# A change to a kernel

A Trainium2 kernel in Tile. Each change is traced through the code before it is run; then its result is given, and at the end why.

## The inputs

From the reference program:

~~~python
D_MODEL = 2048
BATCH = 1
SEQ = 256
DEPTH = 1
EPS = 1e-6
GLA_HEADS = 8
GLA_DV = D_MODEL // 2 // GLA_HEADS
GLA_DK = GLA_DV // 2
GLA_GATE_RANK = 16
GLA_GATE_NORMALIZER = 16.0
GLA_CHUNK = 64
MOBA_HEADS = 8
MOBA_HEAD_DIM = D_MODEL // 2 // MOBA_HEADS
MOBA_BLOCK = 256
MOBA_TOPK = 3
MOBA_QCHUNK = 32
ROPE_THETA = 500000.0
ROPE_DIMS = MOBA_HEAD_DIM // 4
PEER_HEADS = 8
PEER_N_KEYS = 128
PEER_N_EXPERTS = PEER_N_KEYS * PEER_N_KEYS
PEER_QUERY_DIM = 256
PEER_TOPK = 16
PEER_TOKEN_CHUNK = 128
IN_SPLITS = (GLA_HEADS * GLA_DK, GLA_HEADS * GLA_DK, GLA_HEADS * GLA_DV, GLA_HEADS * GLA_DV, GLA_GATE_RANK,
             MOBA_HEADS * MOBA_HEAD_DIM, MOBA_HEADS * MOBA_HEAD_DIM, MOBA_HEADS * MOBA_HEAD_DIM)
IN_WIDTH = sum(IN_SPLITS)
MIX_WIDTH = GLA_HEADS * GLA_DV + MOBA_HEADS * MOBA_HEAD_DIM
kernel_name = "hybrid_gla_moba_peer_adaln"
_drawn_inputs = setup_inputs
def setup_inputs(seed: int = 0) -> dict:
    key = jax.random.key(seed)
    ks = jax.random.split(key, 16)
    D = D_MODEL
    nrm = lambda k, shape, s: jax.random.normal(k, shape, jnp.float32) * s
    return {
        "x": nrm(ks[0], (BATCH, SEQ, D), 1.0),
        "c": nrm(ks[1], (BATCH, D), 1.0),
        "positions": jnp.broadcast_to(jnp.arange(SEQ, dtype=jnp.int32)[None, :], (BATCH, SEQ)),
        "w_ada": nrm(ks[2], (D, 6 * D), 0.5 * D ** -0.5),
        "b_ada": nrm(ks[3], (6 * D,), 0.01),
        "norm1_g": 1.0 + nrm(ks[4], (D,), 0.02),
        "w_in": nrm(ks[5], (D, IN_WIDTH), D ** -0.5),
        "gla_w_a2": nrm(ks[6], (GLA_GATE_RANK, GLA_HEADS * GLA_DK), GLA_GATE_RANK ** -0.5),
        "gla_b_a": nrm(ks[7], (GLA_HEADS * GLA_DK,), 0.1),
        "gla_norm_g": 1.0 + nrm(ks[8], (GLA_DV,), 0.02),
        "moba_q_norm_g": 1.0 + nrm(ks[9], (MOBA_HEAD_DIM,), 0.02),
        "moba_k_norm_g": 1.0 + nrm(ks[10], (MOBA_HEAD_DIM,), 0.02),
        "w_out": nrm(ks[11], (MIX_WIDTH, D), MIX_WIDTH ** -0.5),
        "norm2_g": 1.0 + nrm(ks[12], (D,), 0.02),
        "peer_w_q": nrm(ks[13], (D, PEER_HEADS * PEER_QUERY_DIM), D ** -0.5),
        "peer_sub_keys": nrm(ks[14], (PEER_HEADS, 2, PEER_N_KEYS, PEER_QUERY_DIM // 2), (PEER_QUERY_DIM // 2) ** -0.5),
        "peer_u": nrm(jax.random.fold_in(ks[15], 0), (PEER_N_EXPERTS, D), D ** -0.5),
        "peer_v": nrm(jax.random.fold_in(ks[15], 1), (PEER_N_EXPERTS, D), 1.0),
    }
def setup_inputs(seed=0):
    import zlib
    import numpy as np
    out = dict(_drawn_inputs(seed))
    spreads = {}
    factors = {'norm1_g': 3.979,
     'gla_b_a': 3.576,
     'gla_norm_g': 16.518,
     'moba_q_norm_g': 23.573,
     'moba_k_norm_g': 8.0,
     'norm2_g': 8.0}
    for name, (base, spread) in spreads.items():
        noise = np.random.default_rng([zlib.crc32(name.encode()), seed]).standard_normal(out[name].shape)
        drawn = base * np.exp(spread * noise) if base else spread * noise
        out[name] = __import__('jax').numpy.asarray(drawn.astype(out[name].dtype))
    for name, factor in factors.items():
        out[name] = (out[name] * factor).astype(out[name].dtype)
    return out
~~~

## The kernel

This version passes the check below. Parts that the changes do not touch are left out, as marked.

~~~python
import math
from contextlib import ExitStack
import numpy as np
import concourse.bass as bass
import concourse.tile as tile
from concourse import mybir
from concourse._compat import with_exitstack
F32 = mybir.dt.float32
F32R = mybir.dt.float32r
F16 = mybir.dt.float16
I32 = mybir.dt.int32
U32 = mybir.dt.uint32
AF = mybir.ActivationFunctionType
OP = mybir.AluOpType
AX = mybir.AxisListType
PSUM = bass.MemoryType.PSUM
D = 2048
T = 256
KB = D // 128
# ... lines 20 to 26 left out
def _pieces(value, bits, n):
    out, rest = [], value
    for _ in range(n - 1):
# ... lines 30 to 32 left out
        out.append(p)
        rest -= p
    out.append(float(np.float32(rest)))
    return out
@with_exitstack
def hybrid_layer(ctx, tc, x, c, pos, w_ada, b_cols, n1g, w_in, w_ga, wa2, ba, gla_g, q_g, k_g,
                 w_out, n2g, w_q, keys, u, v, out, dbg=None):
# ... lines 40 to 46 stand in the diff
            nc.sync.dma_start(out=dbg[name], in_=ap)
    def const(shape, dtype, name):
        return consts.tile(shape, dtype, name=name)
    ccol = const([128, KB], F32, "ccol")
    nc.sync.dma_start(out=ccol, in_=c)
    jp = const([128, 128], F32, "jp")
    G.iota(jp, pattern=[[1, 128]], base=0, channel_multiplier=-1, allow_small_or_imprecise_dtypes=True)
    ident = const([128, 128], F32, "ident")
    V.tensor_scalar(ident, jp, 0.0, None, op0=OP.is_equal)
# ... lines 56 to 58 left out
    G.iota(io128, pattern=[[1, 128]], base=0, channel_multiplier=0, allow_small_or_imprecise_dtypes=True)
    io16 = const([128, 16], F32, "io16")
    G.iota(io16, pattern=[[1, 16]], base=0, channel_multiplier=0, allow_small_or_imprecise_dtypes=True)
    nhalf = const([128, 16], F32, "nhalf")
    V.memset(nhalf, -0.5)
    bcol = const([128, 96], F32, "bcol")
    nc.sync.dma_start(out=bcol, in_=b_cols)
    ncol = const([128, 2, KB], F32, "ncol")
    nc.sync.dma_start(out=ncol[:, 0], in_=n1g)
    nc.sync.dma_start(out=ncol[:, 1], in_=n2g)
    mod = const([128, 96], F32, "mod")
# ... lines 70 to 77 stand in the diff
        r = pool.tile([128, n], F32, name=tag, tag=tag)
        G.tensor_scalar(r, ss, 1.0 / width, EPS, op0=OP.mult, op1=OP.add)
        G.tensor_tensor(r, r, nhalf[:, :n], op=OP.pow)
        return r
    def mm3(ps, lh, ll, rh, rl, start, stop):
        P.matmul(ps, lh, rh, start=start, stop=False)
        P.matmul(ps, lh, rl, start=False, stop=False)
        P.matmul(ps, ll, rh, start=False, stop=stop)
    sc = const([128, KB], F32, "sc")
    S.activation(sc, ccol, AF.Exp, scale=-1.0)
# ... lines 88 to 97 stand in the diff
                if kb == 0:
                    V.tensor_scalar(acc, w, sc[:, 0:1], None, op0=OP.mult)
                else:
                    V.scalar_tensor_tensor(acc, w, sc[:, kb:kb + 1], acc, op0=OP.mult, op1=OP.add)
        ps = psum.tile([128, 512], F32, name="ada_ps", tag=tag, bufs=1)
        for k in range(4):
            P.matmul(ps[:, k:k + 1], acc[:, 128 * k:128 * (k + 1)], ones[:, 0:1], start=True, stop=True)
        V.tensor_tensor(mod[:, 4 * ch:4 * ch + 4], ps[:, 0:4], bcol[:, 4 * ch:4 * ch + 4], op=OP.add)
    def split(raw, hlp, eng):
        parts = []
        for hf in range(2):
            t = hlp.tile([128, 2, 1024], F32R, name="hl")
            r = raw[:, 1024 * hf:1024 * (hf + 1)]
            S.activation(t[:, 0], r, AF.Copy)
            eng.tensor_tensor(t[:, 1], r, t[:, 0].bitcast(F32), op=OP.subtract)
            parts.append(t)
        return parts
    def modulated(q, zT4, which):
        full = w4([128, 4, T], "full")
        for k in range(4):
            kb = 4 * q + k
            V.tensor_scalar(full[:, k], zT4[:, k], acol[:, which, kb:kb + 1],
                            mod[:, 48 * which + kb:48 * which + kb + 1], op0=OP.mult, op1=OP.add)
        t = hTp.tile([128, 2, 4, T], F32R, name="hT")
        S.activation(t[:, 0], full, AF.Copy)
        V.tensor_tensor(t[:, 1], full, t[:, 0].bitcast(F32), op=OP.subtract)
        return t
    def a_cols(which, q):
# ... lines 126 to 138 stand in the diff
        return psA.tile([128, 512], F32, name=name, tag="mm", bufs=3)
    def tp_ps(name="tp"):
        return psA.tile([128, 512], F32, name=name, tag="tp", bufs=2)
    def at_ps(name="at"):
# ... lines 143 to 176 stand in the diff
    glag = c1.tile([128, 128], F32, name="glag")
    S.dma_start(out=glag, in_=bass.AP(tensor=gla_g.tensor, offset=gla_g.offset, ap=[[0, 128], [1, 128]]))
# ... lines 179 to 185 stand in the diff
    low = c1.tile([128, 128], F32, name="low")
    V.tensor_scalar(low, jp, 0.0, 0.0625, op0=OP.is_ge, op1=OP.mult)
    V.memset(low[0:64, 64:128], 0.0)
# ... lines 189 to 197 stand in the diff
    V.memset(chunk_of[64:128, 1:2], 0.0625)
    cs = c1.tile([128, 2, 2, 16], F32, name="cs")
    freq = c1.tile([128, 16], F32, name="freq")
    fr = np.power(np.float32(500000.0), -np.arange(16, dtype=np.float32) * np.float32(2.0 / 32))
    for i in range(16):
        G.memset(freq[:, i:i + 1], float(fr[i]))
    posf = c1.tile([128, 2], F32, name="posf")
    V.tensor_copy(posf, posi)
    ang = c1.tile([128, 2, 2, 16], F32, name="ang")
    for tt in range(2):
        G.tensor_scalar(ang[:, tt, 1], freq, posf[:, tt:tt + 1], None, op0=OP.mult)
    kk = c1.tile([128, 2, 2, 16], F32, name="kk")
    magic = 1.5 * 2.0 ** 23
    def reduce_by(a, k, period, bits, n):
        V.tensor_scalar(k, a, 1.0 / period, magic, op0=OP.mult, op1=OP.add)
        V.tensor_scalar(k, k, magic, None, op0=OP.subtract)
        for p in _pieces(period, bits, n):
            V.scalar_tensor_tensor(a, k, -p, a, op0=OP.mult, op1=OP.add)
    reduce_by(ang[:, :, 1], kk[:, :, 1], 2 * math.pi * 4096, 7, 4)
    reduce_by(ang[:, :, 1], kk[:, :, 1], 2 * math.pi, 10, 3)
    V.tensor_scalar(ang[:, :, 0], ang[:, :, 1], math.pi / 2, None, op0=OP.add)
# ... lines 219 to 249 stand in the diff
            sq = w4([128, 8, 128], "sq")
            S.activation(sq, s3, AF.Square)
            ss = wk.tile([128, 8], F32, name="ss8")
            V.tensor_reduce(ss, sq, AX.X, OP.add)
            r = rstd_of(wk, ss, 8, 128, "rs8")
            qn = w4([128, 8, 128], "qn")
            V.tensor_tensor(qn, s3, r[:, :, None].to_broadcast([128, 8, 128]), op=OP.mult)
            G.tensor_tensor(qn, qn, qkg[:, i:i + 1, :].to_broadcast([128, 8, 128]), op=OP.mult)
            cos = cs[:, tt, 0:1, :].to_broadcast([128, 8, 16])
            sin = cs[:, tt, 1:2, :].to_broadcast([128, 8, 16])
            rt = w2([128, 4, 8, 16], "rt")
            V.tensor_tensor(rt[:, 0], qn[:, :, 0:16], cos, op=OP.mult)
            V.tensor_tensor(rt[:, 1], qn[:, :, 16:32], sin, op=OP.mult)
            V.tensor_tensor(rt[:, 2], qn[:, :, 16:32], cos, op=OP.mult)
            V.tensor_tensor(rt[:, 3], qn[:, :, 0:16], sin, op=OP.mult)
            V.tensor_tensor(qn[:, :, 0:16], rt[:, 0], rt[:, 1], op=OP.subtract)
            V.tensor_tensor(qn[:, :, 16:32], rt[:, 2], rt[:, 3], op=OP.add)
            d3 = dst.rearrange("p (h t) -> p h t", h=8)
            for h4 in range(2):
                ps = tp_ps()
                for h in range(4):
                    P.transpose(ps[:, 128 * h:128 * (h + 1)], qn[:, 4 * h4 + h], ident)
                S.activation(d3[:, 4 * h4:4 * h4 + 4, 128 * tt:128 * (tt + 1)],
                             ps.rearrange("p (h t) -> p h t", h=4), AF.Copy)
    mixm = [hTp.tile([128, 2, 4, T], F32R, name="mixm", tag="hT") for _ in range(2)]
    scale = 128.0 ** -0.5
    for tt in range(2):
        nk = tt + 1
        for h2 in range(0, 8, 4 // nk):
            nh = 4 // nk
            ps = at_ps()
            for h in range(nh):
                P.matmul(ps[:, 128 * nk * h:128 * nk * (h + 1)], qT[:, 256 * (h2 + h) + 128 * tt:256 * (h2 + h) + 128 * (tt + 1)],
                         kT[:, 256 * (h2 + h):256 * (h2 + h) + 128 * nk], start=True, stop=True)
            sm = w2([128, nh, 128 * nk], "sm")
            ps3 = ps.rearrange("p (h k) -> p h k", h=nh)
            if nk == 2:
                S.activation(sm[:, :, 0:128], ps3[:, :, 0:128], AF.Copy, scale=scale)
            V.scalar_tensor_tensor(sm[:, :, 128 * tt:], ps3[:, :, 128 * tt:], scale,
                                   cmask[:, None, :].to_broadcast([128, nh, 128]), op0=OP.mult, op1=OP.add)
            mx = wk.tile([128, nh], F32, name="mx")
            V.tensor_reduce(mx, sm, AX.X, OP.max, negate=True)
            den = wk.tile([128, nh], F32, name="den")
            for h in range(nh):
                S.activation(sm[:, h], sm[:, h], AF.Exp, bias=mx[:, h:h + 1], accum_out=den[:, h:h + 1])
            V.reciprocal(den, den)
            V.tensor_tensor(sm, sm, den[:, :, None].to_broadcast([128, nh, 128 * nk]), op=OP.mult)
            pt = tp_ps()
            for h in range(nh):
                for kt in range(nk):
                    P.transpose(pt[:, 128 * (nk * h + kt):128 * (nk * h + kt + 1)], sm[:, h, 128 * kt:128 * (kt + 1)], ident)
            pT = w2([128, 512], "pT")
            S.activation(pT, pt, AF.Copy)
            po = at_ps()
            for h in range(nh):
                for kt in range(nk):
                    P.matmul(po[:, 128 * h:128 * (h + 1)], mv[:, 1024 * kt + 128 * (h2 + h):1024 * kt + 128 * (h2 + h + 1)],
                             pT[:, 128 * (nk * h + kt):128 * (nk * h + kt + 1)], start=kt == 0, stop=kt == nk - 1)
            mt = mixm[h2 // 4]
            po3 = po[:, 0:128 * nh].rearrange("p (h t) -> p h t", h=nh)
# ... lines 310 to 337 stand in the diff
    for tt in range(2):
        ge, gT = big("ge"), big("gT")
        la, qd, kd, ku = (ge[:, 512 * i:512 * (i + 1)] for i in range(4))
        qdT, kdT = gT[:, 0:512], gT[:, 512:1024]
        pz = at_ps("pz")
        P.matmul(pz, gaT[0:17, 128 * tt:128 * (tt + 1)], wa2t[0:17], start=True, stop=True)
        S.activation(ku, pz, AF.Abs)
        S.activation(ku, ku, AF.Exp, scale=-1.0)
        S.activation(ku, ku, AF.Ln, bias=1.0)
        V.scalar_tensor_tensor(la, pz, 0.0, ku, op0=OP.min, op1=OP.subtract)
        pb = at_ps("pb")
        P.matmul(pb, low, la, start=True, stop=True)
        S.activation(qd, pb, AF.Exp)
        S.activation(kd, pb, AF.Exp, scale=-1.0)
        pu = at_ps("pu")
        P.matmul(pu, upp, la, start=True, stop=True)
# ... lines 354 to 360 left out
        V.scalar_tensor_tensor(qd, gq_, 0.125, qd, op0=OP.mult, op1=OP.mult)
        V.tensor_tensor(kd, gk_, kd, op=OP.mult)
        V.tensor_tensor(ku, gk_, ku, op=OP.mult)
        for src, dst in ((qd, qdT), (kd, kdT)):
            ps = tp_ps()
            for hp in range(4):
                P.transpose(ps[:, 128 * hp:128 * (hp + 1)], src[:, 128 * hp:128 * (hp + 1)], ident)
            V.tensor_copy(dst, ps)
        po = []
        for par in range(2):
            pa = at_ps("pa")
            rows = slice(64 * par, 64 * par + 64)
            for h in range(4):
                cols = slice(128 * h, 128 * (h + 1))
# ... lines 375 to 381 stand in the diff
        before = []
        for cc in range(2):
            trow = slice(64 * cc, 64 * (cc + 1))
            before.append(state)
            if tt == 1 and cc == 1:
                break
            pup = at_ps("pup")
            for hh in range(8):
                rows = slice(64 * (hh % 2), 64 * (hh % 2) + 64)
                P.matmul(pup[rows, 128 * (hh // 2):128 * (hh // 2 + 1)], ku[trow, 64 * hh:64 * (hh + 1)],
                         vt[trow, 128 * hh:128 * (hh + 1)], start=True, stop=True)
            new = w2([128, 512], "state")
            for hp in range(4):
                hs = slice(128 * hp, 128 * (hp + 1))
# ... lines 396 to 398 left out
        for hh in range(8):
# ... lines 400 to 404 left out
            am = gT[:, 1024 + 512 * par + 128 * slot:1024 + 512 * par + 128 * (slot + 1)]
# ... lines 406 to 408 left out
        S.activation(sg, g3, AF.Exp, scale=-1.0)
        V.tensor_scalar(sg, sg, 1.0, None, op0=OP.add)
        V.reciprocal(sg, sg)
        G.tensor_tensor(sg, sg, g3, op=OP.mult)
        sq = w4([128, 8, 128], "sq")
# ... lines 414 to 417 left out
        ss = wk.tile([128, 8], F32, name="ss8")
        V.tensor_reduce(ss, sq, AX.X, OP.add)
        r = rstd_of(wk, ss, 8, 128, "rs8")
        V.tensor_tensor(oo, oo, r[:, :, None].to_broadcast([128, 8, 128]), op=OP.mult)
        G.tensor_tensor(oo, oo, glag[:, None, :].to_broadcast([128, 8, 128]), op=OP.mult)
        V.tensor_tensor(oo, oo, sg, op=OP.mult)
        for h4 in range(2):
            ps = tp_ps()
            for h in range(4):
                P.transpose(ps[:, 128 * h:128 * (h + 1)], oo[:, 4 * h4 + h], ident)
            p3 = ps.rearrange("p (h t) -> p h t", h=4)
# ... lines 429 to 438 stand in the diff
        for k in range(4):
            V.tensor_scalar(dg[:, 128 * k:128 * (k + 1)], ident, mod[:, 32 + 4 * q + k:33 + 4 * q + k], None, op0=OP.mult)
        ps = tp_ps("g1")
        P.matmul(ps, ones, dg, start=True, stop=True)
# ... lines 443 to 449 stand in the diff
            if half == 0:
                xr = []
                for tt in range(2):
                    xc = w2([128, 512], "xr")
# ... lines 454 to 460 stand in the diff
                        for tt in range(2):
                            ts, rs = slice(128 * tt, 128 * (tt + 1)), slice(512 * k, 512 * (k + 1))
                            mm3(pss[tt], mix[kb // 4][:, 0, kb % 4, ts], mix[kb // 4][:, 1, kb % 4, ts],
                                parts[hf][:, 0, rs], parts[hf][:, 1, rs], kb == 0, kb == 7)
            for tt in range(2):
                t = x2[tt][:, ns]
                if half == 0:
                    V.tensor_tensor(t, pss[tt], gate1[:, ns], op=OP.mult)
                    G.tensor_tensor(t, t, xr[tt], op=OP.add)
                else:
                    m = w2([128, 512], "mixed")
# ... lines 472 to 479 stand in the diff
    for tt in range(2):
        ss = wk.tile([128, 1], F32, name="ss")
        V.tensor_reduce(ss, ssx[:, tt], AX.X, OP.add)
        r = rstd_of(wk, ss, 1, D, "rs")
        z = big("z2")
        S.activation(z, x2[tt], AF.Copy, scale=r)
        zs.append(z)
    h2 = []
    for q in range(4):
        a_cols(1, q)
        pss = []
        zT4 = w4([128, 4, T], "zT4")
        for k2 in range(2):
            ps = tp_ps()
            for k in range(2):
                for tt in range(2):
                    kb = 4 * q + 2 * k2 + k
# ... lines 497 to 499 left out
    if dbg:
        for tt in range(2):
            dump(f"x2_{tt}", x2[tt])
        for q in range(4):
            dump(f"h2_{q}", h2[q].bitcast(F32))
    idx = const([128, 2, T], F16, "idx")
    ghl = const([128, T, 2], F16, "ghl")
    selt = big("sel")
    sel = selt[:, 0:768].rearrange("p (a b c) -> p a b c", a=2, b=3)
    tv = [selt[:, 1024 + 128 * tt:1152 + 128 * tt].rearrange("p (h k) -> p h k", h=8) for tt in range(2)]
    for h in range(8):
# ... lines 511 to 517 stand in the diff
                cs_ = slice(128 * (kb % 8), 128 * (kb % 8 + 1))
                hq = h2[kb // 4]
                mm3(pq[:, 0:T], pt_[:, 0, cs_], pt_[:, 1, cs_], hq[:, 0, kb % 4], hq[:, 1, kb % 4], kb == 0, kb == KB - 1)
            S.activation(qt[:, cc], pq[:, 0:T], AF.Copy)
        for tt in range(2):
            ps = at_ps("sps")
            for cc in range(2):
                P.matmul(ps[:, 128 * cc:128 * (cc + 1)], qt[:, cc, 128 * tt:128 * (tt + 1)],
                         ktile[:, 128 * (2 * h + cc):128 * (2 * h + cc + 1)], start=True, stop=True)
            tk = w4([128, 4, 256], "tk")
# ... lines 528 to 564 left out
    for tt in range(2):
# ... lines 566 to 568 left out
        den = wk.tile([128, 8], F32, name="ss8")
        V.tensor_reduce(den, ex, AX.X, OP.add)
        V.reciprocal(den, den)
        V.tensor_tensor(sel[:, tt, 2].rearrange("p (h k) -> p h k", h=8), ex,
                        den[:, :, None].to_broadcast([128, 8, 16]), op=OP.mult)
        ps = tp_ps("selT")
        for i in range(3):
            P.transpose(ps[:, 128 * i:128 * (i + 1)], sel[:, tt, i], ident)
        ts = slice(128 * tt, 128 * (tt + 1))
        V.tensor_copy(idx[:, :, ts], ps[:, 0:256].rearrange("p (c t) -> p c t", c=2))
        V.tensor_scalar(ghl[:, ts, 0], ps[:, 256:384], GATE_SCALE, None, op0=OP.mult)
        V.scalar_tensor_tensor(ghl[:, ts, 1], ps[:, 256:384], GATE_SCALE, ghl[:, ts, 0], op0=OP.mult, op1=OP.subtract)
# ... lines 581 to 593 stand in the diff
            cs_ = slice(128 * (kb % 8), 128 * (kb % 8 + 1))
            hq = h2[kb // 4]
            mm3(pa[:, 0:T], pt_[:, 0, cs_], pt_[:, 1, cs_], hq[:, 0, kb % 4], hq[:, 1, kb % 4], kb == 0, kb == KB - 1)
        g = gelp.tile([128, T], F32, name="gel")
        S.activation(g, pa[:, 0:T], AF.Gelu)
        return g
    def g_chunk(gt, grp, ch):
        t0 = 16 * ch
        pg = psU.tile([128, 16, 2, GJ], F32, name="pg", tag="rot")
        eqj = dk.tile([128, 16, GJ], F16, name="eqj")
# ... lines 604 to 616 left out
        V.tensor_reduce(gt[:, :, t0:t0 + 16], pg.rearrange("p t s j -> p j t s"), AX.X, OP.add)
    gate2_todo = [20, 21, 22, 23]
    gel, gts = {}, {}
    for j in range(min(AHEAD - 1, NJ)):
        gel[j] = u_block(j)
    gts[0] = gp.tile([128, GJ, T], F32, name="G")
    for ch in range(16):
        g_chunk(gts[0], 0, ch)
    pout, acc = {}, {}
# ... lines 626 to 639 stand in the diff
        wt = dk.tile([128, 2, T], F32R, name="wt")
        S.activation(wt[:, 0], wf, AF.Copy)
        V.tensor_tensor(wt[:, 1], wf, wt[:, 0].bitcast(F32), op=OP.subtract)
        for n, tt in order:
            if (n, tt) in pout:
                ps, st, sp = pout[n, tt], j == 0, j == NJ - 1
            else:
                ps, st, sp = psU.tile([128, 512], F32, name="rot", tag="rot"), True, True
            pt_ = parts[n // 2]
            rs, ts = slice(512 * (n % 2), 512 * (n % 2 + 1)), slice(128 * tt, 128 * (tt + 1))
            mm3(ps, wt[:, 0, ts], wt[:, 1, ts], pt_[:, 0, rs], pt_[:, 1, rs], st, sp)
            if (n, tt) in acc:
                if j == 0:
                    V.tensor_copy(acc[n, tt], ps)
                else:
                    V.tensor_tensor(acc[n, tt], acc[n, tt], ps, op=OP.add)
        if grp + 1 < NJ // GJ:
            if j % GJ == 0:
# ... lines 658 to 664 stand in the diff
        for k in range(4):
            V.tensor_scalar(dg[:, 128 * k:128 * (k + 1)], ident, mod[:, 80 + 4 * q + k:81 + 4 * q + k], None, op0=OP.mult)
        ps = psU.tile([128, 512], F32, name="g2", tag="rot")
        P.matmul(ps, ones, dg, start=True, stop=True)
        S.activation(gate2[:, 512 * q:512 * (q + 1)], ps, AF.Copy)
    fin = gp.tile([128, 2, 2048], F32, name="fin", tag="G")
    for n, tt in order:
        ns = slice(512 * n, 512 * (n + 1))
        f = fin[:, tt, ns]
        V.tensor_tensor(f, acc[n, tt] if (n, tt) in acc else pout[n, tt], gate2[:, ns], op=OP.mult)
        V.tensor_tensor(f, f, x2[tt][:, ns], op=OP.add)
        nc.sync.dma_start(out=out[128 * tt:128 * (tt + 1), ns], in_=f)
def layout(inputs):
    a = {k: np.asarray(v) for k, v in inputs.items()}
    cc = np.ascontiguousarray
    cols = lambda t: cc(t.reshape(-1, 128).T)
    w_in = a["w_in"]
    main = np.concatenate([w_in[:, 3088:6160], w_in[:, 0:3072]], axis=1)
    return {
        "x": cc(a["x"].reshape(T, D)),
        "c": cc(a["c"].reshape(128, KB)),
        "pos": cc(a["positions"].reshape(2, 128).T),
        "w_ada": cc(a["w_ada"].reshape(128, 4, 4, 24, 512).transpose(3, 1, 0, 2, 4)).reshape(24, 4, 128, 2048),
        "b_cols": cols(a["b_ada"]),
        "n1g": cols(a["norm1_g"]),
        "w_in": cc(main.reshape(4, 4, 128, 12, 512).transpose(3, 0, 2, 1, 4)).reshape(12, 4, 128, 2048),
        "w_ga": cc(w_in[:, 3072:3088].reshape(KB, 128, 16).transpose(1, 0, 2)).reshape(128, KB * 16),
        "wa2": cc(a["gla_w_a2"]),
        "ba": cc(a["gla_b_a"].reshape(1, 512)),
        "gla_g": cc(a["gla_norm_g"].reshape(1, 128)),
        "q_g": cc(a["moba_q_norm_g"].reshape(1, 128)),
        "k_g": cc(a["moba_k_norm_g"].reshape(1, 128)),
        "w_out": cc(a["w_out"].reshape(2, 2, 4, 128, 4, 512)[::-1].transpose(0, 4, 1, 3, 2, 5)).reshape(2, 4, 2, 128, 2048),
        "n2g": cols(a["norm2_g"]),
        "w_q": cc(a["peer_w_q"].reshape(KB, 128, 16, 128).transpose(2, 1, 0, 3)).reshape(16, 128, 2048),
        "keys": cc(a["peer_sub_keys"].reshape(16, 128, 128).transpose(2, 0, 1)).reshape(128, 2048),
        "u": cc(a["peer_u"].reshape(128, 128, KB, 128).transpose(1, 3, 2, 0)).reshape(128, 128, 2048),
        "v": cc(a["peer_v"].reshape(128, 128, D).transpose(1, 0, 2)),
    }
def kernel(**inputs):
    import concourse.bacc as _bacc
# ... lines 706 to 708 left out
    for name, a in layout(inputs).items():
        arrays[f"in_{name}_dram"] = a
        args.append(nc.dram_tensor(f"in_{name}_dram", a.shape, mybir.dt.from_np(a.dtype), kind="ExternalInput").ap())
    args.append(nc.dram_tensor("out_0_dram", (T, D), F32, kind="ExternalOutput").ap())
# ... lines 713 to 716 left out
~~~

## The check

Each version is built for the chip and then run in the instruction-level simulator with its race detector on. The run must end, and the outputs must be finite and agree with the reference within bounds. A version can fail by a data race, a semaphore race, a deadlock, NaN or inf, wrong values, a read of memory that it has not written, or a refusal by the build. The simulator fills memory that was never written with NaN and refuses most reads of bytes that still belong to an earlier tile. Tile gives a tile its slot at its first write; tiles of one tag take their slots in the order in which the code first writes them, while other ready work may be reordered; a deadlock over slots is found when the kernel is built. The race detector takes semaphore waits and drains, with what follows from them, as order. Queue order serves between TensorE's matmuls and transposes, except in the row-tile case below; on another engine it does not order a compute instruction's write after an earlier compute instruction's read, whatever the distance. It also counts as data races, when nothing orders them, two engines on one PSUM bank and 32-partition quadrant, reads included; two matmuls from different row tiles of one tiling mode into one bank and quadrant; and two Pool instructions in which different Q7 cores both read or both write the same 16 partitions, the cores being counted from each operand's start partition. A wait on an engine's compute instruction covers its earlier compute instructions. Most reads of SBUF or PSUM bytes last written under another tensor's name are refused, padding included.

## Change 1, to the kernel above

~~~diff
--- before.py
+++ after.py
@@ -40,7 +40,6 @@
     nc = tc.nc
     V, S, G, P = nc.vector, nc.scalar, nc.gpsimd, nc.tensor
     consts = ctx.enter_context(tc.tile_pool(name="consts", bufs=1))
-    rawp = ctx.enter_context(tc.tile_pool(name="rawp", bufs=4))
     hTp = ctx.enter_context(tc.tile_pool(name="hTp", bufs=6))
     def dump(name, ap):
         if dbg and name in dbg:
@@ -70,8 +69,8 @@
     acol = const([128, 2, KB], F32, "acol")
     posi = const([128, 2], I32, "posi")
     nc.sync.dma_start(out=posi, in_=pos)
-    def load(src):
-        raw = rawp.tile([128, 2048], F32, name="raw")
+    def load(src, pool):
+        raw = pool.tile([128, 2048], F32, name="raw")
         nc.sync.dma_start(out=raw, in_=src)
         return raw
     def rstd_of(pool, ss, n, width, tag):
@@ -88,10 +87,10 @@
     V.tensor_scalar(sc, sc, 1.0, None, op0=OP.add)
     V.reciprocal(sc, sc)
     V.tensor_tensor(sc, sc, ccol, op=OP.mult)
-    def ada_chunk(ch, alloc, psum, tag):
+    def ada_chunk(ch, alloc, pool, psum, tag):
         acc = alloc([128, 512], "ada_acc")
         for b in range(4):
-            raw = load(w_ada[ch, b])
+            raw = load(w_ada[ch, b], pool)
             for k in range(4):
                 kb = 4 * b + k
                 w = raw[:, 512 * k:512 * (k + 1)]
@@ -126,13 +125,15 @@
         V.scalar_tensor_tensor(acol[:, which, 4 * q:4 * q + 4], mod[:, 48 * which + 16 + 4 * q:48 * which + 20 + 4 * q],
                                1.0, ncol[:, which, 4 * q:4 * q + 4], op0=OP.add, op1=OP.mult)
     front = ExitStack()
+    rawp = front.enter_context(tc.tile_pool(name="rawp", bufs=3))
+    adap = front.enter_context(tc.tile_pool(name="adap", bufs=2))
     hlp = front.enter_context(tc.tile_pool(name="hl1", bufs=4))
     pj = front.enter_context(tc.tile_pool(name="pj", bufs=6))
     wk = front.enter_context(tc.tile_pool(name="wk", bufs=2))
     c1 = front.enter_context(tc.tile_pool(name="c1", bufs=1))
     psA = front.enter_context(tc.tile_pool(name="psA", bufs=2, space=PSUM))
     def w4(shape, name, dtype=F32):
-        return wk.tile(shape, dtype, name=name, tag="w4", bufs=4)
+        return wk.tile(shape, dtype, name=name, tag="w4", bufs=3)
     def w2(shape, name, dtype=F32):
         return wk.tile(shape, dtype, name=name, tag="w2", bufs=5)
     def mm_ps(name="mm"):
@@ -143,34 +144,35 @@
         return psA.tile([128, 512], F32, name=name, tag="at", bufs=2)
     def big(name):
         return pj.tile([128, 2048], F32, name=name, tag="pj")
-    zT = [None] * 4
-    xs, zs = [], []
-    for tt in range(2):
-        xt = big(f"x{tt}")
+    def early(name):
+        return hTp.tile([128, 2048], F32, name=name, tag="hT")
+    xs = []
+    for tt in range(2):
+        xt = early(f"x{tt}")
         S.dma_start(out=xt, in_=x[128 * tt:128 * (tt + 1)])
         xs.append(xt)
     for tt in range(2):
-        z = big(f"z{tt}")
-        ss = wk.tile([128, 1], F32, name="ss")
-        S.activation(z, xs[tt], AF.Square, accum_out=ss)
-        r = rstd_of(wk, ss, 1, D, "rs")
-        S.activation(z, xs[tt], AF.Copy, scale=r)
-        zs.append(z)
-    zTt = [big("zTa"), big("zTb")]
+        ss = wk.tile([128, 2], F32, name="ssh")
+        for hf in range(2):
+            S.activation(w4([128, 1024], "sq"), xs[tt][:, 1024 * hf:1024 * (hf + 1)], AF.Square, accum_out=ss[:, hf:hf + 1])
+        V.tensor_tensor(ss[:, 0:1], ss[:, 0:1], ss[:, 1:2], op=OP.add)
+        r = rstd_of(wk, ss[:, 0:1], 1, D, "rs")
+        S.activation(xs[tt], xs[tt], AF.Copy, scale=r)
+    zTt = [early("zTa"), early("zTb")]
     for p2 in range(8):
         ps = tp_ps()
         for k in range(2):
             for tt in range(2):
                 kb = 2 * p2 + k
-                P.transpose(ps[:, 256 * k + 128 * tt:256 * k + 128 * (tt + 1)], zs[tt][:, 128 * kb:128 * (kb + 1)], ident)
+                P.transpose(ps[:, 256 * k + 128 * tt:256 * k + 128 * (tt + 1)], xs[tt][:, 128 * kb:128 * (kb + 1)], ident)
         S.activation(zTt[p2 // 4][:, 512 * (p2 % 4):512 * (p2 % 4 + 1)], ps, AF.Copy)
-    h1 = []
-    for q in range(4):
-        ada_chunk(q, w2, psA, "sm")
-        ada_chunk(4 + q, w2, psA, "sm")
+    def first_h(q):
+        ada_chunk(q, w2, adap, psA, "sm")
+        ada_chunk(4 + q, w2, adap, psA, "sm")
         a_cols(0, q)
         zT4 = zTt[q // 2][:, 1024 * (q % 2):1024 * (q % 2 + 1)].rearrange("p (k t) -> p k t", k=4)
-        h1.append(modulated(q, zT4, 0))
+        return modulated(q, zT4, 0)
+    h1 = first_h(0)
     wa2t = c1.tile([32, 512], F32, name="wa2t")
     S.dma_start(out=wa2t[0:16], in_=wa2)
     S.dma_start(out=wa2t[16:17], in_=ba)
@@ -179,7 +181,7 @@
     qkg = c1.tile([128, 2, 128], F32, name="qkg")
     S.dma_start(out=qkg[:, 0], in_=bass.AP(tensor=q_g.tensor, offset=q_g.offset, ap=[[0, 128], [1, 128]]))
     S.dma_start(out=qkg[:, 1], in_=bass.AP(tensor=k_g.tensor, offset=k_g.offset, ap=[[0, 128], [1, 128]]))
-    wga = c1.tile([128, KB * 16], F32, name="wga")
+    wga = w2([128, KB * 16], "wga")
     S.dma_start(out=wga, in_=w_ga)
     cmask = c1.tile([128, 128], F32, name="cmask")
     V.tensor_scalar(cmask, jp, 0.0, MASKED, op0=OP.is_gt, op1=OP.mult)
@@ -189,9 +191,8 @@
     upp = c1.tile([128, 128], F32, name="upp")
     V.tensor_scalar(upp, jp, 0.0, 0.0625, op0=OP.is_lt, op1=OP.mult)
     V.memset(upp[64:128, 0:64], 0.0)
-    allow = c1.tile([128, 4, 128], U32, name="allow")
-    for h in range(4):
-        V.tensor_scalar(allow[:, h], low, 0.0, None, op0=OP.is_gt)
+    allow = c1.tile([128, 128], U32, name="allow")
+    V.tensor_scalar(allow, low, 0.0, None, op0=OP.is_gt)
     chunk_of = c1.tile([128, 2], F32, name="chunk_of")
     V.memset(chunk_of, 0.0)
     V.memset(chunk_of[0:64, 0:1], 0.0625)
@@ -219,31 +220,40 @@
     reduce_by(ang[:, :, 0], kk[:, :, 0], 2 * math.pi, 10, 3)
     V.tensor_scalar(ang, ang, 3.1415925, -3.1415925, op0=OP.min, op1=OP.max)
     S.activation(cs, ang, AF.Sin)
-    def project(n, dest):
-        pss = [mm_ps(), mm_ps()]
-        for b in range(4):
-            parts = split(load(w_in[n, b]), hlp, G if (b % 4) < 3 else V)
-            for hf in range(2):
-                for k in range(2):
-                    kb = 4 * b + 2 * hf + k
-                    for tt in range(2):
-                        hq = h1[kb // 4]
-                        ts = slice(128 * tt, 128 * (tt + 1))
-                        rs = slice(512 * k, 512 * (k + 1))
-                        mm3(pss[tt], hq[:, 0, kb % 4, ts], hq[:, 1, kb % 4, ts], parts[hf][:, 0, rs], parts[hf][:, 1, rs],
-                            kb == 0, kb == KB - 1)
-        for tt in range(2):
-            S.activation(dest(tt), pss[tt], AF.Copy)
-    late = [8, 9, 10, 11, 12, 16, 13, 17, 14, 18, 15, 19]
-    def ada_late():
-        if late:
-            ada_chunk(late.pop(0), w2, psA, "sm")
-    mq, mk, mv = big("mq"), big("mk"), big("mv")
-    for i, t in enumerate((mq, mk, mv)):
-        for hf in range(2):
-            project(2 * i + hf, lambda tt: t[:, 1024 * tt + 512 * hf:1024 * tt + 512 * (hf + 1)])
-            ada_late()
-    qT, kT = big("qT"), big("kT")
+    mq, mk, mv, gqk, gv, gg = [big(n) for n in ("mq", "mk", "mv", "gqk", "gv", "gg")]
+    gahl = c1.tile([128, 2, KB * 16], F32R, name="gahl")
+    S.activation(gahl[:, 0], wga, AF.Copy)
+    V.tensor_tensor(gahl[:, 1], wga, gahl[:, 0].bitcast(F32), op=OP.subtract)
+    ga = c1.tile([128, 2, 16], F32, name="ga")
+    for q in range(4):
+        hn = first_h(q + 1) if q < 3 else None
+        for n in range(12):
+            parts = split(load(w_in[n, q], rawp), hlp, G)
+            pss = [mm_ps(), mm_ps()]
+            for k in range(4):
+                for tt in range(2):
+                    ts, rs = slice(128 * tt, 128 * (tt + 1)), slice(512 * (k % 2), 512 * (k % 2 + 1))
+                    mm3(pss[tt], h1[:, 0, k, ts], h1[:, 1, k, ts], parts[k // 2][:, 0, rs], parts[k // 2][:, 1, rs], k == 0, k == 3)
+            for tt in range(2):
+                o = (mq, mk, mv, gqk, gv, gg)[n // 2][:, 1024 * tt + 512 * (n % 2):1024 * tt + 512 * (n % 2 + 1)]
+                if q == 0:
+                    S.activation(o, pss[tt], AF.Copy)
+                else:
+                    V.tensor_tensor(o, o, pss[tt], op=OP.add)
+            if n == 7:
+                pga = mm_ps("pga")
+                for tt in range(2):
+                    for k in range(4):
+                        ts, rs = slice(128 * tt, 128 * (tt + 1)), slice(16 * (4 * q + k), 16 * (4 * q + k + 1))
+                        mm3(pga[:, 16 * tt:16 * (tt + 1)], h1[:, 0, k, ts], h1[:, 1, k, ts], gahl[:, 0, rs], gahl[:, 1, rs],
+                            k == 0, k == 3)
+                p3 = pga[:, 0:32].rearrange("p (t r) -> p t r", t=2)
+                if q == 0:
+                    V.tensor_copy(ga, p3)
+                else:
+                    V.tensor_tensor(ga, ga, p3, op=OP.add)
+        h1 = hn
+    qT, kT = early("qT"), early("kT")
     for tt in range(2):
         for i, (src, dst) in enumerate(((mq, qT), (mk, kT))):
             s3 = src[:, 1024 * tt:1024 * (tt + 1)].rearrange("p (h d) -> p h d", h=8)
@@ -310,28 +320,12 @@
             hs, ts = slice(h2 % 4, h2 % 4 + nh), slice(128 * tt, 128 * (tt + 1))
             S.activation(mt[:, 0, hs, ts], po3, AF.Copy)
             V.tensor_tensor(mt[:, 1, hs, ts], po3, mt[:, 0, hs, ts].bitcast(F32), op=OP.subtract)
-    gqk, gv, gg = big("gqk"), big("gv"), big("gg")
-    pga = mm_ps("pga")
-    gahl = c1.tile([128, 2, KB * 16], F32R, name="gahl")
-    S.activation(gahl[:, 0], wga, AF.Copy)
-    V.tensor_tensor(gahl[:, 1], wga, gahl[:, 0].bitcast(F32), op=OP.subtract)
     gaT = c1.tile([32, T], F32, name="gaT")
     V.memset(gaT, 1.0)
-    ga = c1.tile([128, 2, 16], F32, name="ga")
-    for tt in range(2):
-        for kb in range(KB):
-            ts, cs_ = slice(128 * tt, 128 * (tt + 1)), slice(16 * kb, 16 * (kb + 1))
-            mm3(pga[:, 16 * tt:16 * (tt + 1)], h1[kb // 4][:, 0, kb % 4, ts], h1[kb // 4][:, 1, kb % 4, ts],
-                gahl[:, 0, cs_], gahl[:, 1, cs_], kb == 0, kb == KB - 1)
-    V.tensor_copy(ga, pga[:, 0:32].rearrange("p (t r) -> p t r", t=2))
     pgT = tp_ps("pgT")
     for tt in range(2):
         P.transpose(pgT[0:16, 128 * tt:128 * (tt + 1)], ga[:, tt], ident)
     V.tensor_copy(gaT[0:16], pgT[0:16, 0:T])
-    for i, t in enumerate((gqk, gv, gg)):
-        for hf in range(2):
-            project(6 + 2 * i + hf, lambda tt: t[:, 1024 * tt + 512 * hf:1024 * tt + 512 * (hf + 1)])
-            ada_late()
     mixg = [hTp.tile([128, 2, 4, T], F32R, name="mixg", tag="hT") for _ in range(2)]
     state = w2([128, 512], "state")
     G.memset(state, 0.0)
@@ -375,7 +369,7 @@
                 P.matmul(pa[:, cols], kdT[rows, cols], qdT[rows, cols], start=True, stop=True)
             am = gT[:, 1024 + 512 * par:1024 + 512 * (par + 1)]
             G.memset(am, 0.0)
-            V.copy_predicated(am.rearrange("p (h l) -> p h l", h=4), allow, pa.rearrange("p (h l) -> p h l", h=4))
+            V.copy_predicated(am.rearrange("p (h l) -> p h l", h=4), allow[:, None, :].to_broadcast([128, 4, 128]), pa.rearrange("p (h l) -> p h l", h=4))
         oo = w4([128, 8, 128], "oo")
         pos_ = [mm_ps("po0"), mm_ps("po1")]
         vt = gv[:, 1024 * tt:1024 * (tt + 1)]
@@ -429,10 +423,9 @@
             ts = slice(128 * tt, 128 * (tt + 1))
             S.activation(mixg[h4][:, 0, :, ts], p3, AF.Copy)
             V.tensor_tensor(mixg[h4][:, 1, :, ts], p3, mixg[h4][:, 0, :, ts].bitcast(F32), op=OP.subtract)
-    if dbg:
-        for i, m in enumerate(mixg + mixm):
-            dump(f"mix{i}", m.bitcast(F32))
-        dump("mod", mod[:, 0:80])
+    late = [8, 9, 10, 11, 12, 16, 13, 17, 14, 18, 15, 19]
+    for ch in late[:4]:
+        ada_chunk(ch, w2, adap, psA, "sm")
     gate1 = big("gate1")
     for q in range(4):
         dg = w2([128, 512], "dg")
@@ -443,7 +436,7 @@
         S.activation(gate1[:, 512 * q:512 * (q + 1)], ps, AF.Copy)
     x2 = [hTp.tile([128, 2048], F32, name=f"x2{tt}", tag="hT") for tt in range(2)]
     ssx = c1.tile([128, 2, 4], F32, name="ssx")
-    for half, mix in ((0, mixm), (1, mixg)):
+    def out_project(half, mix):
         for n in range(4):
             ns = slice(512 * n, 512 * (n + 1))
             pss = [mm_ps(), mm_ps()]
@@ -454,7 +447,7 @@
                     nc.sync.dma_start(out=xc, in_=x[128 * tt:128 * (tt + 1), ns])
                     xr.append(xc)
             for b in range(2):
-                parts = split(load(w_out[half, n, b]), hlp, G if (b % 2) == 0 else V)
+                parts = split(load(w_out[half, n, b], rawp), hlp, G)
                 for hf in range(2):
                     for k in range(2):
                         kb = 4 * b + 2 * hf + k
@@ -472,8 +465,14 @@
                     V.tensor_tensor(m, pss[tt], gate1[:, ns], op=OP.mult)
                     V.tensor_tensor(t, t, m, op=OP.add)
                     S.activation(m, t, AF.Square, accum_out=ssx[:, tt, n:n + 1])
-    while late:
-        ada_late()
+    out_project(0, mixm)
+    out_project(1, mixg)
+    if dbg:
+        for i, m in enumerate(mixg + mixm):
+            dump(f"mix{i}", m.bitcast(F32))
+    for ch in late[4:]:
+        ada_chunk(ch, w2, adap, psA, "sm")
+    dump("mod", mod[:, 0:80])
     ktile = big("keys")
     S.dma_start(out=ktile, in_=keys)
     zs = []
@@ -511,7 +510,7 @@
         qt = w2([128, 2, T], "qt")
         for cc in range(2):
             u_ = 2 * h + cc
-            parts = split(load(w_q[u_]), hlp, G)
+            parts = split(load(w_q[u_], rawp), hlp, G)
             pq = mm_ps("pq")
             for kb in range(KB):
                 pt_ = parts[kb // 8]
@@ -581,13 +580,14 @@
         if dbg:
             dump(f"sel{tt}", sel[:, tt])
     front.close()
+    raw2 = ctx.enter_context(tc.tile_pool(name="raw2", bufs=4, reuse_waits="tile"))
     hl2 = ctx.enter_context(tc.tile_pool(name="hl2", bufs=6, reuse_waits="tile"))
     gp = ctx.enter_context(tc.tile_pool(name="gp", bufs=2, reuse_waits="tile"))
     gelp = ctx.enter_context(tc.tile_pool(name="gelp", bufs=AHEAD, reuse_waits="tile"))
     dk = ctx.enter_context(tc.tile_pool(name="dk", bufs=2, reuse_waits="tile"))
-    psU = ctx.enter_context(tc.tile_pool(name="psU", bufs=1, space=PSUM))
+    psU = ctx.enter_context(tc.tile_pool(name="psU", bufs=1, space=PSUM, reuse_waits="tile"))
     def u_block(j):
-        parts = split(load(u[j]), hl2, G)
+        parts = split(load(u[j], raw2), hl2, G)
         pa = psU.tile([128, 512], F32, name="pa", tag="A")
         for kb in range(KB):
             pt_ = parts[kb // 8]
@@ -626,14 +626,14 @@
     own = [(0, 0), (1, 0), (1, 1), (2, 0), (3, 0), (3, 1)]
     for o in own:
         pout[o] = psU.tile([128, 512], F32, name="out%d%d" % o, tag="out%d%d" % o)
-    order = [(0, 0), (0, 1), (1, 0), (1, 1), (2, 0), (2, 1), (3, 0), (3, 1)]
+    order = [(0, 1), (0, 0), (1, 0), (2, 1), (1, 1), (2, 0), (3, 0), (3, 1)]
     for o in order:
         if o not in pout:
             acc[o] = dk.tile([128, 512], F32, name="acc%d%d" % o, bufs=1)
     for j in range(NJ):
         if j + AHEAD - 1 < NJ:
             gel[j + AHEAD - 1] = u_block(j + AHEAD - 1)
-        parts = split(load(v[j]), hl2, V)
+        parts = split(load(v[j], raw2), hl2, V)
         grp = j // GJ
         wf = dk.tile([128, T], F32, name="wf")
         V.scalar_tensor_tensor(wf, gel.pop(j), 1.0 / GATE_SCALE, gts[grp][:, j % GJ], op0=OP.mult, op1=OP.mult)
@@ -658,7 +658,7 @@
                 gts[grp + 1] = gp.tile([128, GJ, T], F32, name="G")
             g_chunk(gts[grp + 1], grp + 1, j % GJ)
         if j % 16 == 8 and gate2_todo:
-            ada_chunk(gate2_todo.pop(0), lambda shape, name: dk.tile(shape, F32, name=name, bufs=1), psU, "rot")
+            ada_chunk(gate2_todo.pop(0), lambda shape, name: dk.tile(shape, F32, name=name, bufs=1), raw2, psU, "rot")
     gate2 = gp.tile([128, 2048], F32, name="gate2", tag="G")
     for q in range(4):
         dg = dk.tile([128, 512], F32, name="ada_acc", bufs=1)
~~~

### Trace

1. The diff, hunk by hunk.
- `rawp` leaves the outer stack, and `load` and `ada_chunk` take a pool. `front` gets `rawp` (3), `adap` (2), and tag `w4` goes from 4 to 3.
- `x0`, `x1`, `zTa`, `zTb` move from tag `pj` to tag `hT`. The square sum becomes two halves, and the scaling runs in place.
- `first_h(q)` produces one `hT` at a time. `wga` moves to tag `w2`, and `allow` shrinks to [128,128].
- Projections run q outermost, with partial sums in six `pj` tiles. `ga` is built inside the loop, and `qT`, `kT` move to tag `hT`.
- `copy_predicated` takes a broadcast mask.
- `late` is cut in two, `out_project` becomes a function, and its splits all go to Pool.
- `raw2` is new, `psU` gets `reuse_waits="tile"`, and `order` is permuted.

2. Tag `hT`: does six slots suffice? Each tile is 2048 × 4 = 8 KiB. First writes come as x0, x1, zTa, zTb, hT0, hT1 (`first_h(1)` at q=0), hT2, hT3, qT, kT, mixm0, mixm1, mixg0, mixg1, x2_0, x2_1, then four h2.
- At hT1 six are live. hT2 at q=1 needs x0's slot, which is free once the transposes reading `xs[tt]` end, and these wait on nothing later. hT3 takes x1's.
- qT takes zTa's, last read by `modulated(1)`. kT takes zTb's, last read by `modulated(3)`. mixm takes hT0 and hT1, mixg takes hT2 and hT3, and x2 takes qT and kT, which are dead after attention.
- In `out_project` mixm, mixg and x2 make six. h2 takes the four mix slots after both halves, and x2 stays. No tile needs a slot whose holder waits on that tile.

3. Tag `pj`, six slots: `mq, mk, mv, gqk, gv, gg` fill it. Their first writes occur at q=0 in n order 0, 2, 4, 6, 8, 10, which agrees with the list. `ge` and `gT` of tt=0 take mq and mk, dead after the norm loop. For tt=1, `ge` can take mv, dead after attention. `gT` is first written by `V.tensor_copy(dst, ps)`, after `ku` made its last read of gqk, so even gqk's slot would serve. gate1, keys, two z2 and sel follow dead tiles. This tag has no cycle.

4. Are the partial sums right? For q=0, `S.activation(o, pss[tt], AF.Copy)` writes columns 1024·tt + 512·(n%2), so n=0,1 with tt=0,1 cover all 2048. For q=1..3, V adds in place. The weight row is kb = 4q + k, with `parts[k // 2]` and columns 512·(k%2). The old kb was 4b + 2hf + k, so b=q and hf=k//2 name the same row. Each bank group opens at k==0 and closes at k==3. At q=3 `hn` is None and is never read. The products are the same, summed in fp32 in four pieces.

5. `ga`: at n==7, `pga` receives two groups one after the other, columns 0–15 and 16–31. The second group's start clears the bank's bits but not its data, as the Trainium skill's PSUM page says, and the first group is already complete. `gahl` rows are 16·(4q+k). The read `pga[:, 0:32]` covers written columns only. `pga` joins two `pss` in tag `mm`, with three buffers; all are evacuated by S or V without further PE work, so PE does not block for ever.

6. `wga` in `w2`: its DMA writes all 256 columns, and `gahl` reads them twice before the loop. Before it stand only `ada_acc` of chunks 0 and 4, freed by their matmuls. Later `ada_acc` tiles have four other slots.

7. Sync queue: could `adap` loads and `rawp` loads block each other? `first_h(1)` issues eight loads through two slots, each freed by V's chain, which needs `sc`, present since the start. The `w_in` loads need S and Pool for the split. V's adds on `pss` come after that chain and wait on PE, which waits on the split and on an h1 already built. The edges run forward.

8. Norm: `ss` [128,2] has both columns written by `accum_out`, then column 0 is rewritten and passed as `ss[:, 0:1]`. `rstd_of` reads only that. The `w4` square results are never read; they release after their write. The in-place `S.activation(xs[tt], xs[tt], ...)` follows both reads of xs, and the transposes follow it. Those edges are Tile's to order.

9. `w4` with three slots: `zT4` plus `full` is two, and `sq` plus `qn` is two. In the GLA part `oo`, `sq` and perhaps `sg` are three, and the next tt's `oo` can follow a dead one. In the selection loop only `tk` is printed; lines 528–564 are left out, so nothing can be counted there.

10. Space in bytes per partition.
- Visible consts come to about 5408, with `ones` and `io128` taken as 512 each.
- hTp 49152, rawp 24576, adap 16384, hl1 32768, pj 49152, w4 12288, w2 10240: 194560.
- c1: wa2t 2048, glag 512, qkg 1024, cmask, low, upp and allow 2048, gahl 2048, gaT 1024, cs, ang and kk 768, ga 128, small ones 160: 9760.
- Seven small wk tags twice, padded to 32: 448.

The sum is 210176 against about 212992, so 2816 remain for unseen wk tiles. The growth is 16384 − 8192 − 4096 − 1024 − 1536 + 64 = 1600. The hidden remainder is not printed, so the total stays open rather than closed.

11. `allow[:, None, :].to_broadcast([128, 4, 128])`: a zero step on a free dimension, with dim 0 still stepping a row. The values are the same for all four h as in the old copies. PSUM supplies one tensor input, `pa`. The shapes match `am`'s [128,4,128].

12. `late[:4]` is 8–11, which fills mod 32–47, read by gate1. `late[4:]` fills mod 48–79 before `a_cols(1, q)`. Chunks 20–23 still come from `gate2_todo`, so every mod column is written before its read.

13. After `front.close()`, `raw2` has four buffers, the old `rawp` size, so the second-phase total is unchanged. `psU` has A, rot and six outs, eight banks, over psA's 3+2+2+1. Could a psU matmul meet an S or V read of the old bank? `reuse_waits="tile"` is used by `hl2` and `gp` for the same kind of reuse; its PSUM handling is not printed. One-bank tiles map whole onto whole, so per-tile waits would suffice.

14. `order`: the acc set is still (0,1) and (2,1), each with its own tag. At j=0 `V.tensor_copy` writes acc, and later trips add to it. The final loop takes each (n, tt) once.

15. Splits on Pool read and write SBUF only, from partition 0, so each core keeps its own 16 partitions.

16. Weighing: no certain fault appears. The open risks are the tight front space, three `w4` slots in the hidden top-k lines, and per-tile waits on PSUM, in that order. The riskiest new access is the reuse of `hT` slots by hT2 and qT, closed by the transposes of `xs` and by `modulated` being their last readers. The forecast is a pass.

Verdict before the run: it passes the check (chance of passing: 77 in 100).

### Result

The version passed the check.

## Why change 1 passed

A near version deadlocked:

~~~text
DeadlockException: Deadlock detected!
Tile raw_2662 (needed by I-2663, InstDMACopy from kernel.py::74) is waiting for a slot of tag 'raw' (without tag= or offset=, a tile's tag is its name) of pool 'adap' (bufs=2); all of that tag's slots are held by raw_2650, raw_2656.
Tile ge_2387 (needed by I-2391, InstActivation from kernel.py::271) is waiting for a slot of tag 'pj' of pool 'pj' (bufs=6); all of that tag's slots are held by gg_324, gqk_322, gv_323, mk_326, mq_325, mv_327.
[cut]
~~~

From that version to this one (the hunks that bear on the fault; 4 others are left out):

~~~diff
--- before.py
+++ after.py
@@ -254,4 +254,71 @@
                     V.tensor_tensor(ga, ga, p3, op=OP.add)
         h1 = hn
+    qT, kT = early("qT"), early("kT")
+    for tt in range(2):
+        for i, (src, dst) in enumerate(((mq, qT), (mk, kT))):
+            s3 = src[:, 1024 * tt:1024 * (tt + 1)].rearrange("p (h d) -> p h d", h=8)
+            sq = w4([128, 8, 128], "sq")
+            S.activation(sq, s3, AF.Square)
+            ss = wk.tile([128, 8], F32, name="ss8")
+            V.tensor_reduce(ss, sq, AX.X, OP.add)
+            r = rstd_of(wk, ss, 8, 128, "rs8")
+            qn = w4([128, 8, 128], "qn")
+            V.tensor_tensor(qn, s3, r[:, :, None].to_broadcast([128, 8, 128]), op=OP.mult)
+            G.tensor_tensor(qn, qn, qkg[:, i:i + 1, :].to_broadcast([128, 8, 128]), op=OP.mult)
+            cos = cs[:, tt, 0:1, :].to_broadcast([128, 8, 16])
+            sin = cs[:, tt, 1:2, :].to_broadcast([128, 8, 16])
+            rt = w2([128, 4, 8, 16], "rt")
+            V.tensor_tensor(rt[:, 0], qn[:, :, 0:16], cos, op=OP.mult)
+            V.tensor_tensor(rt[:, 1], qn[:, :, 16:32], sin, op=OP.mult)
+            V.tensor_tensor(rt[:, 2], qn[:, :, 16:32], cos, op=OP.mult)
+            V.tensor_tensor(rt[:, 3], qn[:, :, 0:16], sin, op=OP.mult)
+            V.tensor_tensor(qn[:, :, 0:16], rt[:, 0], rt[:, 1], op=OP.subtract)
+            V.tensor_tensor(qn[:, :, 16:32], rt[:, 2], rt[:, 3], op=OP.add)
+            d3 = dst.rearrange("p (h t) -> p h t", h=8)
+            for h4 in range(2):
+                ps = tp_ps()
+                for h in range(4):
+                    P.transpose(ps[:, 128 * h:128 * (h + 1)], qn[:, 4 * h4 + h], ident)
+                S.activation(d3[:, 4 * h4:4 * h4 + 4, 128 * tt:128 * (tt + 1)],
+                             ps.rearrange("p (h t) -> p h t", h=4), AF.Copy)
+    mixm = [hTp.tile([128, 2, 4, T], F32R, name="mixm", tag="hT") for _ in range(2)]
+    scale = 128.0 ** -0.5
+    for tt in range(2):
+        nk = tt + 1
+        for h2 in range(0, 8, 4 // nk):
+            nh = 4 // nk
+            ps = at_ps()
+            for h in range(nh):
+                P.matmul(ps[:, 128 * nk * h:128 * nk * (h + 1)], qT[:, 256 * (h2 + h) + 128 * tt:256 * (h2 + h) + 128 * (tt + 1)],
+                         kT[:, 256 * (h2 + h):256 * (h2 + h) + 128 * nk], start=True, stop=True)
+            sm = w2([128, nh, 128 * nk], "sm")
+            ps3 = ps.rearrange("p (h k) -> p h k", h=nh)
+            if nk == 2:
+                S.activation(sm[:, :, 0:128], ps3[:, :, 0:128], AF.Copy, scale=scale)
+            V.scalar_tensor_tensor(sm[:, :, 128 * tt:], ps3[:, :, 128 * tt:], scale,
+                                   cmask[:, None, :].to_broadcast([128, nh, 128]), op0=OP.mult, op1=OP.add)
+            mx = wk.tile([128, nh], F32, name="mx")
+            V.tensor_reduce(mx, sm, AX.X, OP.max, negate=True)
+            den = wk.tile([128, nh], F32, name="den")
+            for h in range(nh):
+                S.activation(sm[:, h], sm[:, h], AF.Exp, bias=mx[:, h:h + 1], accum_out=den[:, h:h + 1])
+            V.reciprocal(den, den)
+            V.tensor_tensor(sm, sm, den[:, :, None].to_broadcast([128, nh, 128 * nk]), op=OP.mult)
+            pt = tp_ps()
+            for h in range(nh):
+                for kt in range(nk):
+                    P.transpose(pt[:, 128 * (nk * h + kt):128 * (nk * h + kt + 1)], sm[:, h, 128 * kt:128 * (kt + 1)], ident)
+            pT = w2([128, 512], "pT")
+            S.activation(pT, pt, AF.Copy)
+            po = at_ps()
+            for h in range(nh):
+                for kt in range(nk):
+                    P.matmul(po[:, 128 * h:128 * (h + 1)], mv[:, 1024 * kt + 128 * (h2 + h):1024 * kt + 128 * (h2 + h + 1)],
+                             pT[:, 128 * (nk * h + kt):128 * (nk * h + kt + 1)], start=kt == 0, stop=kt == nk - 1)
+            mt = mixm[h2 // 4]
+            po3 = po[:, 0:128 * nh].rearrange("p (h t) -> p h t", h=nh)
+            hs, ts = slice(h2 % 4, h2 % 4 + nh), slice(128 * tt, 128 * (tt + 1))
+            S.activation(mt[:, 0, hs, ts], po3, AF.Copy)
+            V.tensor_tensor(mt[:, 1, hs, ts], po3, mt[:, 0, hs, ts].bitcast(F32), op=OP.subtract)
     gaT = c1.tile([32, T], F32, name="gaT")
     V.memset(gaT, 1.0)
@@ -399,79 +466,12 @@
                     V.tensor_tensor(t, t, m, op=OP.add)
                     S.activation(m, t, AF.Square, accum_out=ssx[:, tt, n:n + 1])
-    out_project(0, mixg)
-    qT, kT = early("qT"), early("kT")
-    for tt in range(2):
-        for i, (src, dst) in enumerate(((mq, qT), (mk, kT))):
-            s3 = src[:, 1024 * tt:1024 * (tt + 1)].rearrange("p (h d) -> p h d", h=8)
-            sq = w4([128, 8, 128], "sq")
-            S.activation(sq, s3, AF.Square)
-            ss = wk.tile([128, 8], F32, name="ss8")
-            V.tensor_reduce(ss, sq, AX.X, OP.add)
-            r = rstd_of(wk, ss, 8, 128, "rs8")
-            qn = w4([128, 8, 128], "qn")
-            V.tensor_tensor(qn, s3, r[:, :, None].to_broadcast([128, 8, 128]), op=OP.mult)
-            G.tensor_tensor(qn, qn, qkg[:, i:i + 1, :].to_broadcast([128, 8, 128]), op=OP.mult)
-            cos = cs[:, tt, 0:1, :].to_broadcast([128, 8, 16])
-            sin = cs[:, tt, 1:2, :].to_broadcast([128, 8, 16])
-            rt = w2([128, 4, 8, 16], "rt")
-            V.tensor_tensor(rt[:, 0], qn[:, :, 0:16], cos, op=OP.mult)
-            V.tensor_tensor(rt[:, 1], qn[:, :, 16:32], sin, op=OP.mult)
-            V.tensor_tensor(rt[:, 2], qn[:, :, 16:32], cos, op=OP.mult)
-            V.tensor_tensor(rt[:, 3], qn[:, :, 0:16], sin, op=OP.mult)
-            V.tensor_tensor(qn[:, :, 0:16], rt[:, 0], rt[:, 1], op=OP.subtract)
-            V.tensor_tensor(qn[:, :, 16:32], rt[:, 2], rt[:, 3], op=OP.add)
-            d3 = dst.rearrange("p (h t) -> p h t", h=8)
-            for h4 in range(2):
-                ps = tp_ps()
-                for h in range(4):
-                    P.transpose(ps[:, 128 * h:128 * (h + 1)], qn[:, 4 * h4 + h], ident)
-                S.activation(d3[:, 4 * h4:4 * h4 + 4, 128 * tt:128 * (tt + 1)],
-                             ps.rearrange("p (h t) -> p h t", h=4), AF.Copy)
-    mixm = [hTp.tile([128, 2, 4, T], F32R, name="mixm", tag="hT") for _ in range(2)]
-    scale = 128.0 ** -0.5
-    for tt in range(2):
-        nk = tt + 1
-        for h2 in range(0, 8, 4 // nk):
-            nh = 4 // nk
-            ps = at_ps()
-            for h in range(nh):
-                P.matmul(ps[:, 128 * nk * h:128 * nk * (h + 1)], qT[:, 256 * (h2 + h) + 128 * tt:256 * (h2 + h) + 128 * (tt + 1)],
-                         kT[:, 256 * (h2 + h):256 * (h2 + h) + 128 * nk], start=True, stop=True)
-            sm = w2([128, nh, 128 * nk], "sm")
-            ps3 = ps.rearrange("p (h k) -> p h k", h=nh)
-            if nk == 2:
-                S.activation(sm[:, :, 0:128], ps3[:, :, 0:128], AF.Copy, scale=scale)
-            V.scalar_tensor_tensor(sm[:, :, 128 * tt:], ps3[:, :, 128 * tt:], scale,
-                                   cmask[:, None, :].to_broadcast([128, nh, 128]), op0=OP.mult, op1=OP.add)
-            mx = wk.tile([128, nh], F32, name="mx")
-            V.tensor_reduce(mx, sm, AX.X, OP.max, negate=True)
-            den = wk.tile([128, nh], F32, name="den")
-            for h in range(nh):
-                S.activation(sm[:, h], sm[:, h], AF.Exp, bias=mx[:, h:h + 1], accum_out=den[:, h:h + 1])
-            V.reciprocal(den, den)
-            V.tensor_tensor(sm, sm, den[:, :, None].to_broadcast([128, nh, 128 * nk]), op=OP.mult)
-            pt = tp_ps()
-            for h in range(nh):
-                for kt in range(nk):
-                    P.transpose(pt[:, 128 * (nk * h + kt):128 * (nk * h + kt + 1)], sm[:, h, 128 * kt:128 * (kt + 1)], ident)
-            pT = w2([128, 512], "pT")
-            S.activation(pT, pt, AF.Copy)
-            po = at_ps()
-            for h in range(nh):
-                for kt in range(nk):
-                    P.matmul(po[:, 128 * h:128 * (h + 1)], mv[:, 1024 * kt + 128 * (h2 + h):1024 * kt + 128 * (h2 + h + 1)],
-                             pT[:, 128 * (nk * h + kt):128 * (nk * h + kt + 1)], start=kt == 0, stop=kt == nk - 1)
-            mt = mixm[h2 // 4]
-            po3 = po[:, 0:128 * nh].rearrange("p (h t) -> p h t", h=nh)
-            hs, ts = slice(h2 % 4, h2 % 4 + nh), slice(128 * tt, 128 * (tt + 1))
-            S.activation(mt[:, 0, hs, ts], po3, AF.Copy)
-            V.tensor_tensor(mt[:, 1, hs, ts], po3, mt[:, 0, hs, ts].bitcast(F32), op=OP.subtract)
-    out_project(1, mixm)
+    out_project(0, mixm)
+    out_project(1, mixg)
     if dbg:
         for i, m in enumerate(mixg + mixm):
             dump(f"mix{i}", m.bitcast(F32))
-        dump("mod", mod[:, 0:80])
     for ch in late[4:]:
         ada_chunk(ch, w2, adap, psA, "sm")
+    dump("mod", mod[:, 0:80])
     ktile = big("keys")
     S.dma_start(out=ktile, in_=keys)
~~~

Tag `pj` has six slots, and `big(n) for n in ("mq", "mk", "mv", "gqk", "gv", "gg")` fills all six during the projections. The next first write in that tag is `S.activation(ku, pz, AF.Abs)`, into `ge`. It needs a projection that is already dead.

In the passing version the norm loop `for i, (src, dst) in enumerate(((mq, qT), (mk, kT)))` and the attention, whose matmul into `po` reads `mv`, precede the GLA loop. So `mq`, `mk` and `mv` are released by work that needs no new `pj` slot.

The near version put this block after `out_project(0, mixg)`, hence after GLA. GLA still needed `gqk`, `gv` and `gg`, and the moved block still needed the other three: the norm loop `mq` and `mk`, attention `mv`. The message names the holders: `ge_2387`, needed by an InstActivation, waits while those six tiles hold the tag. The moved block reads nothing of `out_project(0, mixg)`; what holds it back is tag order. Its `sq` and `qn` share tag `w4` with GLA's `oo` and `sq`, which come earlier in the code and follow from `ge`, and its `qT` and `kT` share tag `hT` with `mixg`. So the releases stand behind the wait.

The `raw_2662` wait in `adap` is likely a consequence. The message is cut, so that link is not shown.

Before this change, `gqk`, `gv` and `gg` were projected after attention, which protected the tag. The deciding rule, a slot at first write and first writes of a tag in code order, comes from the check's text. The slot holders come from the message.

The trace in hindsight. Step 3 decided it: "`ge` and `gT` of tt=0 take mq and mk, dead after the norm loop", with `mv` dead after attention. That is the order the near version broke. The recount agrees: 210176 bytes in step 10, growth 1600, and eight banks in step 13.

Three doubts rested on left-out lines or unprinted builder behaviour: the front space in step 10, three `w4` slots in step 9, and per-tile waits on PSUM in step 13. The pass settles them for this build and simulator run; nothing about the chip follows.

To carry over. When a change makes all of a tag's slots live at once, find the next tile first written in that tag and check that some holder's last reader comes before it in the code and does not depend on it.
